# A change to a kernel

A Trainium2 kernel in raw Bass. Each change is traced through the code before it is run; then its result is given, and at the end why.

## The inputs

From the reference program:

~~~python
D_MODEL = 1024
BATCH = 1
SEQ = 1024
DEPTH = 2
DEC_BATCH = 8
DEC_SEQ = 8
PAST_LEN = 256
PAGE_SIZE = 128
N_A_LAYERS = DEPTH // 2
N_B_LAYERS = DEPTH - N_A_LAYERS
CONV_W = 3
D_FF = 4 * D_MODEL
N_HEADS = 16
N_KV = 4
HEAD_DIM = D_MODEL // N_HEADS
GROUP = N_HEADS // N_KV
N_BRANCH = 3
L_CMP = 32
L_SEL = 64
N_SEL = 8
WINDOW = 512
Q_BLOCK = 128
EPS = 1e-6
NEG = -1e30
FORCE = 1e4
kernel_name = 'yoco_shortconv_nsa_step'
_drawn_inputs = setup_inputs
def setup_inputs(seed: int = 0) -> dict:
    key = jax.random.key(seed)
    ks = jax.random.split(key, 24)
    n_pages = PAST_LEN // PAGE_SIZE
    n_used = DEC_BATCH * n_pages
    n_pool = n_used + n_used // 4
    w_buf = min(WINDOW, PAST_LEN)
    row = (2, N_KV, HEAD_DIM)
    def w(k, shape, fan_in):
        return jax.random.normal(k, shape, jnp.float32) * fan_in ** -0.5
    def gain(k, shape):
        return 1.0 + 0.02 * jax.random.normal(k, shape, jnp.float32)
    page_table = jax.random.permutation(ks[0], n_pool)[:n_used].reshape(DEC_BATCH, n_pages).astype(jnp.int32)
    return {
        'x_prompt': jax.random.normal(ks[1], (BATCH, SEQ, D_MODEL), jnp.float32),
        'x_sample': jax.random.normal(ks[2], (DEC_BATCH, DEC_SEQ, D_MODEL), jnp.float32),
        'cache_cmp_kv': jax.random.normal(ks[3], (n_pool, PAGE_SIZE) + row, jnp.float32),
        'cache_slc_kv': jax.random.normal(ks[4], (n_pool, PAGE_SIZE) + row, jnp.float32),
        'cache_win_kv': jax.random.normal(ks[5], (DEC_BATCH, w_buf) + row, jnp.float32),
        'state_conv': jax.random.normal(ks[6], (N_A_LAYERS, DEC_BATCH, CONV_W - 1, D_MODEL), jnp.float32),
        'page_table': page_table,
        'norm1': gain(ks[7], (DEPTH, D_MODEL)),
        'a_w_in': w(ks[8], (N_A_LAYERS, D_MODEL, 3 * D_MODEL), D_MODEL),
        'a_conv_w': w(ks[9], (N_A_LAYERS, CONV_W, D_MODEL), CONV_W),
        'a_w_out': w(ks[10], (N_A_LAYERS, D_MODEL, D_MODEL), D_MODEL),
        'kv_norm': gain(ks[11], (D_MODEL,)),
        'w_kv': w(ks[12], (D_MODEL, N_BRANCH * 2 * N_KV * HEAD_DIM), D_MODEL),
        'kc_norm': gain(ks[13], (HEAD_DIM,)),
        'ks_norm': gain(ks[14], (HEAD_DIM,)),
        'kw_norm': gain(ks[15], (HEAD_DIM,)),
        'b_w_qg': w(ks[16], (N_B_LAYERS, D_MODEL, N_HEADS * HEAD_DIM + N_HEADS * N_BRANCH), D_MODEL),
        'b_q_norm': gain(ks[17], (N_B_LAYERS, HEAD_DIM)),
        'b_w_o': w(ks[18], (N_B_LAYERS, N_HEADS * HEAD_DIM, D_MODEL), N_HEADS * HEAD_DIM),
        'norm2': gain(ks[19], (DEPTH, D_MODEL)),
        'w_up': w(ks[20], (DEPTH, D_MODEL, D_FF), D_MODEL),
        'w_down': w(ks[21], (DEPTH, D_FF, D_MODEL), D_FF),
    }
def setup_inputs(seed=0):
    import zlib
    import numpy as np
    out = dict(_drawn_inputs(seed))
    spreads = {}
    factors = {'kv_norm': 2.798,
     'kc_norm': 105.416,
     'ks_norm': 14.281,
     'kw_norm': 42.524,
     'b_q_norm': 8.0,
     'norm2': 2.824,
     'cache_cmp_kv': 5.678}
    for name, (base, spread) in spreads.items():
        noise = np.random.default_rng([zlib.crc32(name.encode()), seed]).standard_normal(out[name].shape)
        drawn = base * np.exp(spread * noise) if base else spread * noise
        out[name] = __import__('jax').numpy.asarray(drawn.astype(out[name].dtype))
    for name, factor in factors.items():
        out[name] = (out[name] * factor).astype(out[name].dtype)
    return out
~~~

## The kernel

This version passes the check below. Parts that the changes do not touch are left out, as marked.

~~~python
from contextlib import ExitStack
import concourse.bass as bass
import concourse.mybir as mybir
import numpy as np
F32 = mybir.dt.float32
F32R = mybir.dt.float32r
BF16 = mybir.dt.bfloat16
I32 = mybir.dt.int32
ALU = mybir.AluOpType
ACT = mybir.ActivationFunctionType
AX = mybir.AxisListType
P = 128
D = 1024
KC = D // P
TP, TS = 1024, 64
PIECE = 364
T = 3 * PIECE
# ... lines 18 to 20 left out
NS = 8
PAST = 256
NH, NKV, HD = 16, 4, 64
# ... lines 24 to 45 left out
        self.eng, self.sem, self.done, self.start, self.it, self.step = eng, sem, 0, 0, None, 0
# ... lines 47 to 53 left out
        self.it, self.step, self.start = it, step, self.done
# ... lines 55 to 58 left out
        self.done, self.it = self.start + (last - first) * self.step, None
def sp_units(sp, st, lo, hi, looped=True):
# ... lines 61 to 83 left out
def pe_tile(pe, st, hi, lo, chunks, cols, m_set, slot, k_wait=None):
    for k in range(chunks):
        if k_wait is not None:
# ... lines 87 to 94 left out
def pe_unit(pe, st, u, m, slot, stage=None):
# ... lines 96 to 98 left out
    k_wait = None if stage is None else (lambda k: pe.wait_ge(st.h_ready, KC * stage + k + 1))
# ... lines 100 to 112 left out
def dve_recip(dve, st, n):
    dve.wait_ge(st.rt_ready, 3 * n + 3)
    dve.reciprocal(st.rs[:, 0:T], st.rs[:, 0:T]).then_inc(st.rs_ready, 1)
# ... lines 116 to 134 left out
def pool_sumsq(pool, st, n, wait):
    base = 15 * n
    for k in range(KC):
        wait(k)
        if k == 0:
            pool.tensor_tensor(st.sqacc[:, 0:T], st.x[:, 0, 0:T], st.x[:, 0, 0:T], ALU.mult).then_inc(st.sq_sum, 1)
            pool.wait_ge(st.sq_sum, base + 1)
            continue
        pool.tensor_tensor(st.sq[:, 0:T], st.x[:, k, 0:T], st.x[:, k, 0:T], ALU.mult).then_inc(st.sq_sum, 1)
        pool.wait_ge(st.sq_sum, base + 2 * k)
        pool.tensor_tensor(st.sqacc[:, 0:T], st.sqacc[:, 0:T], st.sq[:, 0:T], ALU.add).then_inc(st.sq_sum, 1)
# ... lines 146 to 166 left out
def dve_conv(dve, st):
    w = st.convw
    def body(it, first):
        for j in range(6):
# ... lines 171 to 182 left out
            elif j % 3 == 1:
                dve.wait_ge(st.acc_ready, u + 1)
                dve.wait_ge(st.acc_free, u)
                if not first or par:
                    dve.wait_ge(st.pool_u, 4 * c)
                dve.tensor_tensor(three(st.u0), acc, three(st.cgs), ALU.mult).then_inc(st.acc_free, 1)
            else:
                ue = st.uext[:, par, :]
                us = ue[:, TP + 2:TP + 2 + NS * 10].rearrange("p (s t) -> p s t", t=10)
                zs = st.z[:, TP:TP + TS].rearrange("p (s t) -> p s t", t=8)
# ... lines 193 to 198 left out
                for i in (1, 0):
                    dve.wait_ge(st.conv_z, n0 + (2 if i else 4))
                    dve.scalar_tensor_tensor(out=st.z[:, 0:TP], in0=ue[:, i:TP + i], scalar=cw[i],
                                             in1=st.z[:, 0:TP], op0=ALU.mult, op1=ALU.add).then_inc(st.conv_z, 1)
                    dve.scalar_tensor_tensor(out=zs, in0=us[:, :, i:8 + i], scalar=cw[i],
                                             in1=zs, op0=ALU.mult, op1=ALU.add).then_inc(st.conv_z, 1)
# ... lines 205 to 211 left out
def pool_conv(pool, st):
    def body(it, first):
        for par in range(2):
            c = it * 2 + par
            ue = st.uext[:, par, :]
            us = ue[:, TP + 2:TP + 2 + NS * 10].rearrange("p (s t) -> p s t", t=10)
            if first and par == 0:
                pool.wait_ge(st.rs_ready, 1)
            if not first:
# ... lines 221 to 226 left out
            u0s, rss = (v[:, TP:TP + TS].rearrange("p (s t) -> p s t", t=8) for v in (st.u0, st.rs))
# ... lines 228 to 234 left out
            pool.tensor_tensor(yz, yz, st.rs[:, 0:T], ALU.mult).then_inc(st.yz_ready, 1)
# ... lines 236 to 248 left out
def dve_add(dve, st, u0, m0):
    with dve.Fori(0, 4) as it:
        for j in range(2):
            dve_split_w(dve, st, it * 2 + (u0 + j + 1), (j + 1) % 2)
            dve.wait_ge(st.acc_ready, it * 2 + (m0 + j + 1))
            x = three(st.x[:, bass.ds(it * 2 + j, 1), 0:T], True)
            dve.tensor_tensor(x, st.acc[:, 3 * j:3 * j + 3, 0:PIECE], x, ALU.add).then_inc(st.acc_free, 1)
def pe_mlp(pe, st, u0, m0, h0, stage, norm):
# ... lines 257 to 263 stand in the diff
            for half in range(2):
                m = 4 + (j - 4) * 2 + half
                pe.wait_ge(st.acc_free, s * MLP_M + (m0 + m - 1))
# ... lines 267 to 273 left out
def act_mlp(act, st, u0, m0, h0, norm):
    def body(s, first, last):
        for j in range(8):
            if first and j == 0:
# ... lines 278 to 280 left out
            elif not (first and j == 1) and not (last and j == 7):
# ... lines 282 to 293 left out
def dve_mlp(dve, st, u0, m0, h0, norm):
    def body(s, first, last):
        for j in range(8):
            if first and j == 0:
# ... lines 298 to 300 left out
            elif not (first and j == 1) and not (last and j == 7):
# ... lines 302 to 313 left out
            else:
                for half in range(2):
# ... lines 316 to 318 left out
                    x = three(st.x[:, m - 4, 0:T])
                    dve.tensor_tensor(x, st.acc[:, 3 * (m % 2):3 * (m % 2) + 3, 0:PIECE], x, ALU.add).then_inc(
# ... lines 321 to 325 left out
def three(a, whole=False):
    if whole:
        a = a.rearrange("p a t -> p (a t)")
    return a[:, 0:T].rearrange("p (n t) -> p n t", t=PIECE)
TILES = 9
ROWS = [P] * 8 + [TS]
# ... lines 332 to 335 left out
def pe_rows(pe, st):
    pe.wait_ge(st.sq_sum, 15 * 3)
    for i in range(TILES):
# ... lines 339 to 345 stand in the diff
                  stop=(n == 2 * NS - 1)).then_inc(st.cc_used, 1)
    def second(q):
        r, i = divmod(q, TILES)
        kind, rows = rows_kind(r), ROWS[i]
        if kind == "raw" and i < 8:
# ... lines 351 to 353 left out
            if i == 0 and r == 1:
                pe.wait_ge(st.pool_out, 1)
            pe.matmul(st.aux[:, r, 0:GC], st.pool_p[:, 28 - 4 * i:28 - 4 * i + P], st.krow[:, q % 3, :],
                      start=(i == 0), stop=(i == 7)).then_inc(st.pooled, 1)
        elif kind == "k":
            n = tr_index(q)
            pe.wait_ge(st.kn_ready, kn_index(q) + 1)
            if n < 2:
                pe.wait_ge(st.pool_out, 3)
            else:
                pe.wait_ge(st.kt_evac, n - 1)
            for g in range(NKV):
                ins = pe.transpose(st.aux[0:HD, n % 2, g * rows:(g + 1) * rows],
                                   st.kn[0:rows, q % 3, g * HD:(g + 1) * HD], st.ident[0:rows, 0:rows])
            ins.then_inc(st.kt_ready, 1)
    for q in range(N_G * TILES + 2):
        if q < N_G * TILES:
# ... lines 371 to 376 left out
            for k in range(KC):
# ... lines 378 to 382 left out
                    ins = pe.matmul(st.acc[0:rows, q % 6, 0:cols], h[:, k, i * P:i * P + rows], w[:, k, 0:cols],
                                    start=(k == 0 and n_pass == 0), stop=(k == KC - 1 and n_pass == 2))
# ... lines 385 to 390 stand in the diff
    act.wait_ge(st.row_ss, 1)
    act.activation(st.rrow[:, :], st.aux[:, 0, 0:18].rearrange("p (i b) -> p i b", b=2)[:, :, 0], ACT.Sqrt,
# ... lines 393 to 429 left out
    def kt(q):
        r, i = divmod(q, TILES)
        if rows_kind(r) == "k":
            n, rows = tr_index(q), ROWS[i]
            act.wait_ge(st.kt_ready, n + 1)
            act.activation(st.kt[:, r // 2 - 1, :, i * P:i * P + rows],
                           st.aux[0:HD, n % 2, 0:NKV * rows].rearrange("p (g t) -> p g t", g=NKV),
# ... lines 437 to 449 left out
def dve_rows(dve, st):
# ... lines 451 to 460 left out
    def squares(q):
        r, i = divmod(q, TILES)
        if rows_kind(r) in ("k", "q"):
# ... lines 464 to 468 left out
            dve.tensor_reduce(st.kss[0:rows, q % 3, :], st.ksq[0:rows, :].rearrange("p (g d) -> p g d", d=HD),
                              AX.X, ALU.add).then_inc(st.k_ss, 1)
            dve.wait_ge(st.k_ss, n + 1)
    def norm(q):
        r, i = divmod(q, TILES)
        if rows_kind(r) in ("k", "q"):
# ... lines 475 to 494 left out
            dve.tensor_tensor(out.rearrange("p (g d) -> p g d", d=HD), kn0,
                              st.rgain[0:rows, gain, :].unsqueeze(1).to_broadcast([rows, NKV, HD]),
# ... lines 497 to 505 stand in the diff
            for r in range(2):
                dve.wait_ge(st.pooled, 8 * r + 8)
                dve.tensor_copy(st.means[:, 0, r * GC:(r + 1) * GC], st.aux[:, r, 0:GC]).then_inc(st.pool_out, 1)
# ... lines 509 to 515 left out
    for n, rows in ((0, P), (8, TS)):
        g = st.gates[0:rows, n:(8 if n == 0 else 9), :]
        dve.tensor_scalar(g, g, 1.0, None, ALU.add).then_inc(st.gate, 1)
# ... lines 519 to 521 left out
def row_stores(q):
# ... lines 523 to 527 left out
    if r >= 4:
        n = NS if i == 8 else int(i >= 4)
    return n, "kn" if kind == "k" else "v" if kind == "v" and i < 8 else "krow"
def sp_rows(sp, st):
# ... lines 532 to 543 left out
    for n in range(2 * NS):
        if n >= 4:
            sp.wait_ge(st.cc_used, n - 3)
        sp.dma_start(st.cc[:, n % 4, :], page(sp, st, st.cmp_pool, n)).then_inc(st.cc_in[n % 4], 16)
    sp.dma_start(st.x_spill, st.x[:, :, :]).then_inc(st.spilled, 16)
    for r in range(N_G):
        if r + 1 < N_G:
            load(r + 1)
        for i in range(TILES):
# ... lines 553 to 565 left out
            sem = st.v_out if sem is None else sem[q % 3]
# ... lines 567 to 571 left out
            else:
                for s in range(NS):
                    sp.dma_start(st.s_win[s, PAST - 8:PAST, c:c + GC], src[8 * s:8 * s + 8, :]).then_inc(sem, 16)
class Stores:
    def __init__(self, st):
        self.st, self.before = st, {}
        n = {"kn": [0] * 3, "krow": [0] * 3}
        for q in range(N_G * TILES):
            self.before[q] = {w: tuple(v) for w, v in n.items()}
            k, w = row_stores(q)
# ... lines 582 to 588 stand in the diff
    items = [("qt", 0, 0), ("qt", 0, 1), ("cmp", 0), ("pct", 0), ("pcv", 0)]
# ... lines 590 to 609 stand in the diff
    def __init__(self):
        self.items = schedule()
        self.index = {it: n for n, it in enumerate(self.items)}
        self.units = [it for it in self.items if it[0] in ("u", "su")]
        self.unit = {it: n for n, it in enumerate(self.units)}
        self.pieces, self.first, self.upto = [], {}, {}
        for it in self.units:
            self.first[it] = len(self.pieces)
            blocks = [(j, b) for j in range(self.n_heads(it)) for b in range(self.blocks(it))]
            for c in range(0, len(blocks), 4):
                self.pieces.append(blocks[c:c + 4])
            self.upto[it] = len(self.pieces)
        self.groups = []
        for it in self.units:
            g = self.group_key(it)
            if not self.groups or self.groups[-1] != g:
# ... lines 626 to 631 stand in the diff
                self.last_s[it[1]] = n
    @staticmethod
    def n_heads(it):
# ... lines 635 to 639 left out
    def blocks(it):
        if it[0] == "su":
# ... lines 642 to 646 left out
def heads(st, i):
    if i < 8:
        return lambda h: st.qt[:, i % 2, h, :]
    return lambda h: st.q2h[:, h, :]
def taken(st, eng, n):
    eng.wait_ge(st.set_free[n % 2], n // 2 + 1)
def pe_attention(pe, st, plan):
    def scores(n, it):
        kind, i = it[0], it[1]
        if n >= 2:
            taken(st, pe, n - 2)
# ... lines 658 to 661 left out
        rows = ROWS[i] if kind not in ("su",) else P
        if kind == "qt":
# ... lines 664 to 668 left out
        elif kind == "cmp":
            for half in range(1 if i == 8 else 2):
                taken(st, pe, plan.index[("qt", i, half)])
# ... lines 672 to 680 left out
        elif kind == "pct":
# ... lines 682 to 685 left out
        elif kind == "pcv":
            taken(st, pe, plan.index[("pct", i)])
            nj, vc = (4, st.vc_p) if i < 8 else (8, st.vc_s)
            w = D // nj
            for j in range(nj):
# ... lines 691 to 697 stand in the diff
        elif kind == "u":
            br = it[3]
            nb, b0 = plan.blocks(it), plan.first_block(it)
            masked = br == 0 and i >= 4
            if masked and it[2] == 0:
                taken(st, pe, plan.index[("sel", i)])
# ... lines 704 to 732 left out
        ins.then_inc(st.s_ready, 1)
    def transposes(it):
        taken(st, pe, plan.index[it])
        p = st.p[:, plan.unit[it] % 2, :]
        stride = heads_at_once(it[1])[1] if it[0] == "u" else 0
        for pc in range(plan.first[it], plan.upto[it]):
# ... lines 739 to 741 left out
            for k, (j, b) in enumerate(plan.pieces[pc]):
                w = 8 if it[0] == "su" and b == 2 else P
                ins = pe.transpose(bank[0:w, k * P:(k + 1) * P], p[:, j * stride + b * P:j * stride + b * P + w],
                                   st.ident[:, :])
            ins.then_inc(st.pt_ready, 1)
    def products(it):
        group = plan.group[plan.group_key(it)]
        ob = st.aux[:, group % 2, :]
        if group >= 2:
            pe.wait_ge(st.o_free, group - 1)
        for pc in range(plan.first[it], plan.upto[it]):
            pe.wait_ge(st.pt_taken[pc % 2], pc // 2 + 1)
            pt = st.pt[:, plan.unit[it] % 2, (pc - plan.first[it]) * 512:(pc - plan.first[it] + 1) * 512]
            if it[0] == "u":
                br = it[3]
                for k, (j, b) in enumerate(plan.pieces[pc]):
                    h = it[2] + j
                    col = (br * 4 + h % 4) * HD
                    ins = pe.matmul(ob[:, col:col + HD], pt[:, k * P:(k + 1) * P],
                                    st.v[:, br, plan.first_block(it) + b, (h // 4) * HD:(h // 4 + 1) * HD],
                                    start=(b == 0), stop=(b == plan.blocks(it) - 1))
            else:
                s, br = it[1:]
                for g in range(NKV):
                    for j in range(3):
                        w = 8 if j == 2 else P
                        v = (st.vnew[:, s % 2, br, g * HD:(g + 1) * HD] if j == 2
                             else st.vcc[:, s % 2, br, j, g * HD:(g + 1) * HD])
                        ins = pe.matmul(ob[32 * g:32 * g + 32, br * HD:(br + 1) * HD],
                                        pt[0:w, j * P + 32 * g:j * P + 32 * g + 32], v,
                                        start=(j == 0), stop=(j == 2))
            ins.then_inc(st.pv_done, 1)
    before, before2 = None, None
# ... lines 775 to 781 stand in the diff
        if before is not None:
            transposes(before)
        if before2 is not None:
            products(before2)
        before, before2 = (it if it[0] in ("u", "su") else None), before
def take_pieces(eng, copy, st, plan, it, parity):
    un = plan.unit[it]
    for pc in range(plan.first[it], plan.upto[it]):
        if pc % 2 != parity:
            continue
        eng.wait_ge(st.pt_ready, pc + 1)
        if un >= 2:
            eng.wait_ge(st.pv_done, plan.upto[plan.units[un - 2]])
        a, w = (pc - plan.first[it]) * 512, len(plan.pieces[pc]) * P
        if it[0] == "su":
# ... lines 797 to 800 left out
def act_attention(act, st, plan):
    def copy(out, src):
        return act.activation(out, src, ACT.Copy)
    before, exp_due = None, {}
    for n, it in enumerate(plan.items):
        if it == LAST:
# ... lines 807 to 815 left out
        rows = ROWS[i] if kind != "su" else P
        if kind == "cmp":
            exp_due[min(n + 2, plan.index[("pct", i)])] = i
        elif kind != "pcv":
            act.wait_ge(st.s_ready, n + 1)
        if kind == "qt":
            if i >= 2 and it[2] == 0:
                act.wait_ge(st.s_ready, plan.last_s[i - 2] + 1)
            if i == 8:
                copy(st.q2h[:, :, :], s[0:HD, :].rearrange("p (h t) -> p h t", t=TS))
                copy(st.q2[:, :, :].rearrange("p s (h t) -> p s h t", t=8),
                     s[0:HD, :].rearrange("p (h s t) -> p s h t", h=NH, s=NS)).then_inc(free, 1)
            else:
                copy(st.qt[:, i % 2, 8 * it[2]:8 * it[2] + 8, :],
# ... lines 830 to 832 left out
        elif kind == "pct":
            w = (4 if i < 8 else 8) * rows
            copy(st.q[:, i, 0:w], s[:, 0:w]).then_inc(free, 1)
        elif kind == "ot":
            act.activation(st.hhi[:, :, i * P:i * P + rows],
                           s[:, 0:KC * rows].rearrange("p (c t) -> p c t", c=KC), ACT.Copy).then_inc(st.ot_hi, 1)
        elif kind in ("u", "su"):
            un = plan.unit[it]
            if un >= 2:
                act.wait_ge(st.pt_ready, plan.upto[plan.units[un - 2]])
            group = plan.group[plan.group_key(it)]
            if group >= 2:
                act.wait_ge(st.o_free, group - 1)
            act.wait_ge(st.max_ready, un + 1)
            w = PAST + 8 if kind == "su" else plan.blocks(it) * P
            for j in range(plan.n_heads(it)):
                a = j * heads_at_once(i)[1] if kind == "u" else 0
                col = it[2] if kind == "su" else it[3] * 4 + it[2] % 4 + j
                ins = act.activation(st.p[:, un % 2, a:a + w], s[:, a:a + w], ACT.Exp,
                                     bias=st.nmax[:, un % 4, j:j + 1], accum_out=st.sums[:, group % 2, col:col + 1])
            ins.then_inc(free, 1)
        if before is not None:
            take_pieces(act, copy, st, plan, before, 1)
        before = it if kind in ("u", "su") else None
def pool_attention(pool, st, plan):
# ... lines 858 to 881 left out
    def due_add(group, key):
        pool.wait_ge(st.o_free, group + 1)
        if key[0] == "p":
            i, g = key[1:]
            t = st.comb[:, :]
            o = st.oacc[:, i % 2, g * GC:(g + 1) * GC]
            pool.tensor_tensor(st.comb2[:, :], t[:, 0:GC], t[:, GC:2 * GC], ALU.add).then_inc(st.comb_used, 1)
            pool.wait_ge(st.comb_used, group + 1)
# ... lines 890 to 900 stand in the diff
            i, last = it[1], plan.index[("pct", it[1])]
            order += [(n + 0.5, less_max, (i,)), (min(n + 2, last) + (0.5 if n + 2 < last else -0.4), only_valid, (i,)),
                      (min(n + 3, last) + (0.5 if n + 3 < last else -0.3), over_sum, (i,)),
# ... lines 904 to 913 stand in the diff
        for g in range(NKV):
            ins = pe.transpose(st.aux[0:HD, w, g * rows:(g + 1) * rows], st.kn[0:rows, w, g * HD:(g + 1) * HD],
# ... lines 916 to 922 left out
def prep_dve(dve, st):
# ... lines 924 to 928 left out
    for h in range(4):
        chain(dve.tensor_copy(st.vc_p[32 * h:32 * h + 32, :, h * HD:(h + 1) * HD],
                              st.means[32 * h:32 * h + 32, 0, GC:2 * GC].rearrange("p (g d) -> p g d", d=HD)))
    for h in range(2):
        chain(dve.tensor_copy(st.vc_s[64 * h:64 * h + 64, :, h * HD:(h + 1) * HD],
                              st.means[64 * h:64 * h + 64, 1, GC:2 * GC].rearrange("p (g d) -> p g d", d=HD)))
    for w, rows in ((0, 32), (1, 64)):
        m = st.means[0:rows, w, 0:GC]
        chain(dve.tensor_tensor(st.ksq[0:rows, :], m, m, ALU.mult))
        dve.tensor_reduce(st.kss[0:rows, w, :], st.ksq[0:rows, :].rearrange("p (g d) -> p g d", d=HD), AX.X,
                          ALU.add).then_inc(st.prep_ss, 1)
# ... lines 940 to 949 left out
        src = st.aux[0:HD, w, 0:NKV * rows].rearrange("p (g n) -> p g n", g=NKV)
# ... lines 951 to 955 left out
def dve_attention(dve, st, plan):
    def sums(i):
# ... lines 958 to 961 left out
        dve.tensor_reduce(c, pc, AX.X, ALU.add).then_inc(st.c_sum, 1)
# ... lines 963 to 967 left out
    def choose(i):
        n = i - 4
        dve.wait_ge(st.pc_step, 3 * i + 3)
        if n:
            dve.wait_ge(st.s_ready, plan.index[("sel", i - 1)] + 1)
# ... lines 973 to 976 left out
        dve.tensor_reduce(st.pairs[:, :], st.pc[:, 0:512].rearrange("p (m b) -> p m b", b=2), AX.X,
                          ALU.add).then_inc(st.imp_read, 1)
# ... lines 979 to 981 left out
        chain(dve.tensor_reduce(st.imp[:, :, :], st.pairs[:, :].rearrange("p (g h b) -> p g b h", g=4, h=4), AX.X,
                                ALU.add))
        chain(dve.tensor_tensor(st.imp[:, :, :], st.imp[:, :, :],
                                st.keep[:, n, :].unsqueeze(1).to_broadcast([P, 4, 16]), ALU.mult))
        chain(dve.tensor_tensor(st.imp[:, :, :], st.imp[:, :, :],
                                st.force[:, n, :].unsqueeze(1).to_broadcast([P, 4, 16]), ALU.add))
# ... lines 988 to 994 left out
    def combine(group):
        key = plan.groups[group]
        dve.wait_ge(st.pv_done, plan.upto[plan.last_unit[key]])
        if group:
            dve.wait_ge(st.comb_used, group)
        w = 8 if key[0] == "p" else 2
        rec, coef = st.rec[:, 0:w], st.coef[:, 0:w]
        dve.reciprocal(rec, st.sums[:, group % 2, 0:w]).then_inc(st.coef_step, 1)
        dve.wait_ge(st.coef_step, 2 * group + 1)
        if w == 8:
            i, g = key[1:]
            gate = st.gates[:, i, :].rearrange("p (h b) -> p b h", b=3)[:, 1:3, 4 * g:4 * g + 4]
            dve.tensor_tensor(coef.rearrange("p (b h) -> p b h", b=2), rec.rearrange("p (b h) -> p b h", b=2), gate,
                              ALU.mult).then_inc(st.coef_step, 1)
        else:
            if key[1] == 0:
                dve.wait_ge(st.gs_in, 16 * NH)
            dve.tensor_tensor(coef, rec, st.gs[:, key[1], 1:3], ALU.mult).then_inc(st.coef_step, 1)
        dve.wait_ge(st.coef_step, 2 * group + 2)
        dve.tensor_tensor(st.comb[:, 0:w * HD].rearrange("p (u d) -> p u d", d=HD),
                          st.aux[:, group % 2, 0:w * HD].rearrange("p (u d) -> p u d", d=HD),
                          coef.unsqueeze(2).to_broadcast([P, w, HD]), ALU.mult).then_inc(st.o_free, 1)
        dve.wait_ge(st.o_free, group + 1)
    due = {}
    for n, it in enumerate(plan.items):
        if it[0] == "cmp":
            due.setdefault(min(n + 3, plan.index[("pct", it[1])]), []).append((sums, it[1]))
            if 4 <= it[1] < 8:
                due.setdefault(n + 5, []).append((choose, it[1]))
    for g, key in enumerate(plan.groups):
        due.setdefault(min(plan.index[plan.last_unit[key]] + 4, plan.index[LAST]), []).append((combine, g))
    before = None
    for n in range(len(plan.items)):
        if plan.items[n] == LAST:
# ... lines 1029 to 1032 left out
        it = plan.items[n]
        kind, i = it[0], it[1]
        s, free = st.sets[n % 2], st.set_free[n % 2]
        rows = ROWS[i] if kind != "su" else P
        if kind in ("u", "su", "cmp", "pcv"):
            dve.wait_ge(st.s_ready, n + 1)
        if kind == "cmp":
            nk = 32 if i < 8 else 64
            pc = st.pc[0:rows, 0:NH * nk].rearrange("p (h k) -> p h k", h=NH)
            if i:
                dve.wait_ge(st.s_ready, plan.index[("pct", i - 1)] + 1)
            add = (st.cadd_p[:, i, :] if i < 8 else st.cadd_s[0:rows, :]).unsqueeze(1).to_broadcast([rows, NH, nk])
            dve.tensor_tensor(pc, s[0:rows, 0:NH * nk].rearrange("p (h k) -> p h k", h=NH), add,
                              ALU.add).then_inc(free, 1)
            taken(st, dve, n)
            dve.tensor_reduce(st.cmax[0:rows, :], pc, AX.X, ALU.max).then_inc(st.c_max, 1)
        elif kind == "pcv":
            if i >= 2:
                dve.wait_ge(st.s_ready, plan.index[("ot", i - 2)] + 1)
            dve.tensor_copy(st.oacc[0:rows, i % 2, :], s[0:rows, :]).then_inc(free, 1)
        elif kind == "ot":
            dve.wait_ge(st.ot_hi, i + 1)
            cols = slice(i * P, i * P + rows)
            dve.tensor_tensor(st.hlo[:, :, cols], s[:, 0:KC * rows].rearrange("p (c t) -> p c t", c=KC),
                              st.hhi[:, :, cols].bitcast(F32), ALU.subtract).then_inc(free, 1)
        elif kind in ("u", "su"):
            un = plan.unit[it]
            if kind == "su":
                dve.tensor_tensor(s[:, PAST:PAST + 8], s[:, PAST:PAST + 8], st.smask[:, :], ALU.add).then_inc(
                    st.su_masked, 1)
                dve.wait_ge(st.su_masked, 2 * it[1] + it[2] + 1)
            w = PAST + 8 if kind == "su" else plan.blocks(it) * P
# ... lines 1065 to 1070 left out
        if before is not None:
            take_pieces(dve, dve.tensor_copy, st, plan, before, 0)
        before = it if kind in ("u", "su") else None
def sp_attention(sp, st, plan):
    sp.wait_ge(st.gate, 4)
    sp.dma_start(st.g_dram, st.gates[0:TS, 8, :]).then_inc(st.g_out, 16)
    for w in range(3):
        sp.wait_ge(st.krow_out[w], 16 * st.stores.total["krow"][w])
        sp.wait_ge(st.kn_out[w], 16 * st.stores.total["kn"][w])
    sp.wait_ge(st.v_out, 16 * V_STORES)
    sp.wait_ge(st.g_out, 16)
# ... lines 1082 to 1088 stand in the diff
            sp.wait_ge(st.pv_done, plan.upto[("su", s - 2, 1)])
        sem = st.sc_in[slot]
        for a in range(2):
            sp.dma_start(st.ktc[:, slot, 0, :, a * P:(a + 1) * P],
                         page(sp, st, st.slc_kt, 2 * s + a).rearrange("d (g t) -> d g t", g=NKV)).then_inc(sem, 16)
            sp.dma_start(st.vcc[:, slot, 0, a, :], page(sp, st, st.slc_v, 2 * s + a)).then_inc(sem, 16)
        sp.dma_start(st.ktc[:, slot, 1, :, :], st.win_kt[s]).then_inc(sem, 16)
# ... lines 1096 to 1108 stand in the diff
    r, i = divmod(q, TILES)
    return sum(TILES for s in range(r) if rows_kind(s) in ("k", "q")) + (i if rows_kind(r) in ("k", "q") else 0)
def tr_index(q):
    r, i = divmod(q, TILES)
    return sum(TILES for s in range(r) if rows_kind(s) == "k") + (i if rows_kind(r) == "k" else 0)
# ... lines 1114 to 1141 left out
def build(nc, w_units, w_rows, w_gate, xT, gains, convw, hist, rgain, cmp_pool, slc_kt, slc_v, win_kt, win_v,
          cache_win, page_table, ones, ident, causal, low, onehot, pool_p, pool_s, cadd_p, ok_p, cadd_s, ok_s,
          keep, force, smask, yT, p_cmp, p_slc, p_win, cstT, s_cmp, s_slc, s_win):
    with ExitStack() as ctx:
        class State:
            pass
        st = State()
        st.stores = Stores(st)
        plan = Plan()
        st.w_units, st.w_rows, st.w_gate = w_units, w_rows, w_gate
        st.cmp_pool, st.slc_kt, st.slc_v, st.win_kt, st.win_v = cmp_pool, slc_kt, slc_v, win_kt, win_v
        st.p_rows, st.s_rows, st.p_win, st.s_win = [p_cmp, p_slc], [s_cmp, s_slc], p_win, s_win
        st.x_spill = nc.dram_tensor("x_spill", [P, 8, T], F32, kind="Internal").ap()
        st.g_dram = nc.dram_tensor("g_dram", [TS, 48], F32, kind="Internal").ap()
        st.o_dram = nc.dram_tensor("o_dram", [TS, D], F32, kind="Internal").ap()
        top = [((nc.sbuf_base + 31) // 32) * 32]
        def at(name, shape, dt, offset):
            return nc.alloc_sbuf_tensor_at(name, shape, dt, offset=offset)
# ... lines 1160 to 1162 left out
        def own(name, shape, dt=F32):
            n = (2 if dt is BF16 else 4)
# ... lines 1165 to 1167 left out
        A, B, C, R, E = region(36864), region(2 * 8 * T * 4), region(51200), region(24576), region(31424)
        st.x = at("x", [P, 8, T], F32, A)
        st.q = at("q", [P, TILES, D], F32, A)
# ... lines 1171 to 1177 stand in the diff
        st.hidhi, st.hidlo = at("hidhi", [P, 4, T], F32R, C), at("hidlo", [P, 4, T], F32R, C + 4 * T * 4)
        st.kt = at("kt", [HD, 2, NKV, TP + TS], F32, C)
        st.v = at("v", [P, 2, 8, GC], F32, C + 34816)
        st.const_in = at("const_in", [P, 2, P], F32, C)
        st.onehot_in = at("onehot_in", [16, 16], F32, C + 1024)
        st.raw = at("raw", [P, 2, UNIT], F32, R)
        st.whi, st.wlo = at("whi", [P, 2, UNIT], F32R, R + 8192), at("wlo", [P, 2, UNIT], F32R, R + 16384)
        st.rraw = at("rraw", [P, KC, GC], F32, R)
        st.rhi, st.rlo = at("rhi", [P, KC, GC], F32R, R + 8192), at("rlo", [P, KC, GC], F32R, R + 16384)
        st.p = at("p", [P, 2, D], F32, R)
        st.pt = at("pt", [P, 2, D], F32, R + 8192)
        st.comb = at("comb", [P, 512], F32, R + 16384)
        st.comb2 = at("comb2", [P, GC], F32, R + 18432)
        st.vc_p = at("vc_p", [P, NKV, GC], F32, R + 19456)
        st.pairs = at("pairs", [P, 256], F32, R + 23552)
        W = 4384
        st.sqacc = at("sqacc", [P, 1152], F32, E)
        st.rs = at("rs", [P, T], F32, E + 4608)
        st.z = at("z", [P, T], F32, E + 4608 + W)
        st.sq = at("sq", [P, T], F32, E + 4608 + 2 * W)
        st.cgs = at("cgs", [P, T], F32, E + 4608 + 2 * W)
        st.u0 = at("u0", [P, T], F32, E + 4608 + 3 * W)
        st.uext = at("uext", [P, 2, 1108], F32, E + 4608 + 4 * W)
        st.r = at("r", [P, 2, T], F32, E + 4608 + 2 * W)
        st.r2 = at("r2", [P, 2, T], F32, E + 4608 + 4 * W)
        st.krow = at("krow", [P, 3, GC], F32, E + 4608)
        st.kn = at("kn", [P, 3, GC], F32, E + 7680)
        st.ksq = at("ksq", [P, GC], F32, E + 10752)
        st.kn0 = at("kn0", [P, GC], F32, E + 11776)
        st.kss = at("kss", [P, 3, NKV], F32, E + 12800)
        st.kroot = at("kroot", [P, 3, NKV], F32, E + 12864)
        st.krs = at("krs", [P, NKV], F32, E + 12928)
        st.means = at("means", [P, 2, 512], F32, E + 17760)
        st.rrow = at("rrow", [P, TILES], F32, E + 21856)
        st.nrrow = at("nrrow", [P, TILES], F32, E + 21920)
        st.cc = at("cc", [P, 4, 512], F32, E + 4608 + 4 * W)
        st.qt = at("qt", [HD, 2, NH, P], F32, E)
        st.q2, st.q2h = at("q2", [HD, NS, P], F32, E), at("q2h", [HD, NH, TS], F32, E + 4096)
        st.oacc = at("oacc", [P, 2, D], F32, E + 16384)
        st.pc = at("pc", [P, D], F32, E + 24576)
        st.vc_s = at("vc_s", [P, NKV, P], F32, E + 28672)
        st.ones, st.ident = own("ones", [P, P]), own("ident", [P, P])
        st.gains = own("gains", [P, 5, 8])
        st.convw = own("convw", [P, 8, 3])
        H = region(1088)
        st.hist, st.cst = at("hist", [P, 8, 16], F32, H), at("cst", [P, 8, 18], F32, H + 512)
        st.bias_t = at("bias_t", [16, NKV, P], BF16, H)
        st.eps, st.eps64 = own("eps", [P, 1]), own("eps64", [P, 1])
        st.gates = own("gates", [P, TILES, 48])
        st.rgain = own("rgain", [P, 4, HD])
        st.pool_p, st.pool_s = own("pool_p", [P, 28 + P]), own("pool_s", [P, 60 + P])
        st.identb, st.causal = own("identb", [P, P], BF16), own("causal", [P, P], BF16)
        st.low, st.onehot = own("low", [P, P], BF16), own("onehot", [16, 16], BF16)
        st.cadd_p, st.ok_p = own("cadd_p", [P, 8, 32]), own("ok_p", [P, 8, 32])
        st.cadd_s, st.ok_s = own("cadd_s", [TS, 64]), own("ok_s", [TS, 64])
        st.keep, st.force = own("keep", [P, 4, 16]), own("force", [P, 4, 16])
        st.smask = own("smask", [P, 8])
        st.kct_p, st.kct_s = own("kct_p", [HD, NKV, 32]), own("kct_s", [HD, NKV, 64])
        st.nmax, st.sums = own("nmax", [P, 4, 4]), own("sums", [P, 2, 8])
        st.cmax, st.csum = own("cmax", [P, NH]), own("csum", [P, NH])
        st.rec, st.coef = own("rec", [P, 8]), own("coef", [P, 8])
        st.gs = own("gs", [P, NS, 3])
        st.imp, st.left, st.bias = own("imp", [P, 4, 16]), own("left", [P, 4, 16]), own("bias", [P, 4, 16])
        st.top = own("top", [P, 4, 8])
        st.pages = own("pages", [1, 16], I32)
        st.acc = ctx.enter_context(nc.psum_tensor("acc", [P, 6, 512], F32))
        st.aux = ctx.enter_context(nc.psum_tensor("aux", [P, 2, 512], F32))
        st.sets = [st.acc[:, 2 * i:2 * i + 2, :].rearrange("p a n -> p (a n)") for i in range(2)]
        def sem(name):
            return ctx.enter_context(nc.semaphore(name))
        def sem_ring(name, n):
            return [sem(f"{name}{i}") for i in range(n)]
        st.w_hi, st.w_split, st.acc_ready = sem("w_hi"), sem("w_split"), sem("acc_ready")
        st.acc_free, st.h_hi, st.h_ready = sem("acc_free"), sem("h_hi"), sem("h_ready")
        st.sq_sum, st.ss_ready, st.rt_ready = sem("sq_sum"), sem("ss_ready"), sem("rt_ready")
        st.rs_ready, st.pool_u, st.conv_z = sem("rs_ready"), sem("pool_u"), sem("conv_z")
        st.cst_ready, st.yz_ready, st.sq_ready = sem("cst_ready"), sem("yz_ready"), sem("sq_ready")
        st.hid_hi, st.hid_ready, st.small = sem("hid_hi"), sem("hid_ready"), sem("small")
        st.zeroed, st.stored, st.tiny_done = sem("zeroed"), sem("stored"), sem("tiny_done")
        st.row_ss, st.row_root, st.row_rs0 = sem("row_ss"), sem("row_root"), sem("row_rs0")
        st.row_rs, st.row_evac, st.row_ready = sem("row_rs"), sem("row_evac"), sem("row_ready")
        st.r_raw, st.r_hi, st.r_lo = sem("r_raw"), sem("r_hi"), sem("r_lo")
        st.r_used, st.cc_used, st.pooled = sem("r_used"), sem("cc_used"), sem("pooled")
        st.pool_out, st.k_sq, st.k_ss = sem("pool_out"), sem("k_sq"), sem("k_ss")
        st.k_root, st.k_norm, st.kn_ready = sem("k_root"), sem("k_norm"), sem("kn_ready")
        st.kt_ready, st.kt_evac, st.v_out = sem("kt_ready"), sem("kt_evac"), sem("v_out")
        st.spilled, st.gate, st.prep_step = sem("spilled"), sem("gate"), sem("prep_step")
        st.prep_ss, st.prep_root, st.prep_kn = sem("prep_ss"), sem("prep_root"), sem("prep_kn")
        st.prep_t, st.prep, st.s_ready = sem("prep_t"), sem("prep"), sem("s_ready")
        st.pt_ready, st.pv_done, st.o_free = sem("pt_ready"), sem("pv_done"), sem("o_free")
        st.max_ready, st.su_masked, st.pc_step = sem("max_ready"), sem("su_masked"), sem("pc_step")
# ... lines 1269 to 1277 stand in the diff
        st.krow_out = sem_ring("krow_out", 3)
        st.kn_out = sem_ring("kn_out", 3)
        st.set_free = sem_ring("set_free", 2)
        st.pt_taken = sem_ring("pt_taken", 2)
        st.sc_in = sem_ring("sc_in", 2)
# ... lines 1283 to 1290 left out
        def _(sp):
# ... lines 1292 to 1296 left out
            sp.wait_ge(st.cst_ready, 8)
            sp.dma_start(cstT, st.cst[:]).then_inc(st.stored, 16)
            sp.dma_start(s_win[:, 0:PAST - 8, :], cache_win[:, 8:PAST, :]).then_inc(st.stored, 16)
# ... lines 1300 to 1305 stand in the diff
            sp.wait_ge(st.stored, 48)
        @block.gpsimd
# ... lines 1308 to 1336 left out
        def _(dve):
            for ins in (dve.memset(st.eps[:], EPS), dve.memset(st.eps64[:], HD * EPS),
                        dve.memset(st.sqacc[:, T:1152], 0.0), dve.memset(st.uext[:], 0.0),
                        dve.memset(st.z[:, TP:T], 0.0)):
# ... lines 1341 to 1358 left out
            dve.wait_ge(st.x_back, 16)
# ... lines 1360 to 1363 left out
        def _(pe):
            pe.wait_ge(st.small, small_done)
            pe_conv(pe, st)
            pe_add(pe, st, U_OUT, M_OUT, 1)
            pe_mlp(pe, st, U_MLP0, M_MLP0, 0, 2, 1)
# ... lines 1369 to 1375 stand in the diff
    if kind == "cols":
        k, m = w.shape[0] // P, w.shape[1] // P
        return w.reshape(k, P, m, P).transpose(2, 1, 0, 3).reshape(m, P, UNIT)
def w_all(a_w_in, a_w_out, w_up, w_down, b_w_o):
    w_in = units(np.asarray(a_w_in[0]), "cols")
    conv = np.stack([w_in[8:16], w_in[16:24], w_in[0:8]], 1).reshape(CONV_U, P, UNIT)
    parts = [conv, units(np.asarray(a_w_out[0]), "cols")]
    for layer in range(2):
        up = units(np.asarray(w_up[layer]), "cols").reshape(SLICES, 4, P, UNIT)
        down = np.asarray(w_down[layer]).reshape(SLICES, 4, P, 4, 256).transpose(0, 3, 2, 1, 4).reshape(SLICES, 4, P, UNIT)
        parts.append(np.concatenate([up, down], 1).reshape(SLICES * MLP_U, P, UNIT))
        if layer == 0:
            parts.append(units(np.asarray(b_w_o[0]), "cols"))
    return np.concatenate(parts)
def constants():
# ... lines 1391 to 1398 left out
    ok = (32 * (np.arange(32) + 1) - 1)[None, None] <= t.T[:, :, None]
    c["cadd_p"], c["ok_p"] = np.where(ok, 0, NEG), ok
    m = np.arange(TS)
    ok = m[None] // 8 == m[:, None] // 8
    c["cadd_s"], c["ok_s"] = np.where(ok, 0, NEG), ok
    cur, blk = (t[4:].T // 64)[:, :, None], np.arange(16)[None, None]
# ... lines 1405 to 1408 left out
    return {k: np.ascontiguousarray(v, dtype=np.float32) for k, v in c.items()}
def layout(x_prompt, x_sample, cache_cmp_kv, cache_slc_kv, cache_win_kv, state_conv, page_table, norm1, a_w_in,
# ... lines 1411 to 1417 left out
    x = np.zeros((D, T), x_prompt.dtype)
    x[:, 0:TP], x[:, TP:TP + TS] = x_prompt[0].T, x_sample.reshape(TS, D).T
    pages, w_qg = cache_cmp_kv.shape[0], b_w_qg[0]
    c = constants()
    ins = {
# ... lines 1423 to 1428 left out
        "hist": state_conv[0].reshape(2 * NS, KC, P).transpose(2, 1, 0),
# ... lines 1430 to 1434 left out
        "win_v": cache_win_kv[:, :, 1].reshape(NS, PAST, GC),
        "cache_win": cache_win_kv.reshape(NS, PAST, 2 * GC),
        "page_table": page_table.reshape(1, 2 * NS),
# ... lines 1438 to 1440 left out
    return {k: np.ascontiguousarray(v) for k, v in ins.items()}
OUTS = {"yT": (P, KC, T), "p_cmp": (TP, 512), "p_slc": (TP, 512), "p_win": (512, 512), "cstT": (P, KC, 18),
        "s_cmp": (TS, 512), "s_slc": (TS, 512), "s_win": (NS, PAST, 512)}
def results(r):
    y = r["yT"].transpose(1, 0, 2).reshape(D, T)
    cst = r["cstT"].transpose(2, 1, 0).reshape(18, D)
    row = (2, NKV, HD)
    return (y[:, 0:TP].T.reshape(1, TP, D), y[:, TP:TP + TS].T.reshape(NS, 8, D),
# ... lines 1449 to 1451 left out
def kernel(**inputs):
# ... lines 1453 to 1457 left out
    for name, a in ins.items():
        arrays[f"in_{name}_dram"] = a
        args.append(nc.dram_tensor(f"in_{name}_dram", a.shape, mybir.dt.from_np(a.dtype), kind="ExternalInput").ap())
    for name, shape in OUTS.items():
        args.append(nc.dram_tensor(f"out_{name}_dram", shape, F32, kind="ExternalOutput").ap())
# ... lines 1463 to 1465 left out
~~~

## The check

Each version is built for the chip and then run in the instruction-level simulator with its race detector on. The run must end, and the outputs must be finite and agree with the reference within bounds. A version can fail by a data race, a semaphore race, a deadlock, NaN or inf, wrong values, a read of memory that it has not written, or a refusal by the build. The simulator fills memory that was never written with NaN and refuses most reads of bytes that still belong to an earlier tile.

## Change 1, to the kernel above

~~~diff
--- before.py
+++ after.py
@@ -257,7 +257,7 @@
     def body(s, first):
         for j in range(4):
             pe_unit(pe, st, s * MLP_U + (u0 + j), s * MLP_M + (m0 + j), j % 2, stage if first and j == 0 else None)
-            if first and j == 1:
+            if first and j == 0:
                 pe_sumsq(pe, st, norm)
         for j in range(4, 8):
             pe.wait_ge(st.w_split, s * MLP_U + (u0 + j + 1))
@@ -339,7 +339,7 @@
         ins = pe.matmul(st.aux[:, 0, 2 * i:2 * i + 2], st.sqacc[:, i * P:(i + 1) * P], st.ones[:, 0:2],
                         start=True, stop=True)
     ins.then_inc(st.row_ss, 1)
-    for n in range(2 * NS):
+    def cached(n):
         pe.wait_ge(st.cc_in[n % 4], 16 * (n // 4) + 16)
         off = 60 - (8 * (n // 2) + 4 * (n % 2))
         pe.matmul(st.aux[:, 1, :], st.pool_s[:, off:off + P], st.cc[:, n % 4, :], start=(n == 0),
@@ -385,6 +385,9 @@
                 if i == 8 and k < KC - 1:
                     ins.then_inc(st.r_used, 1)
             ins.then_inc(st.row_ready, 1)
+        if q < NS:
+            cached(2 * q)
+            cached(2 * q + 1)
         if q >= 2:
             second(q - 2)
 def act_rows(act, st):
@@ -497,9 +500,10 @@
                               ALU.mult).then_inc(st.kn_ready, 1)
             dve.wait_ge(st.kn_ready, n + 1)
     split(0)
-    dve.wait_ge(st.cc_used, 2 * NS)
-    dve.tensor_copy(st.means[:, 1, :], st.aux[:, 1, :]).then_inc(st.pool_out, 1)
     for q in range(N_G * TILES + 1):
+        if q == TILES - 1:
+            dve.wait_ge(st.cc_used, 2 * NS)
+            dve.tensor_copy(st.means[:, 1, :], st.aux[:, 1, :]).then_inc(st.pool_out, 1)
         if q == N_KVG * TILES:
             dve_split_x(dve, st, 4, st.x, 3)
         if q == 2 * TILES + 1:
@@ -582,7 +586,7 @@
             if k and w != "v":
                 n[w][q % 3] += k
         self.total = {w: tuple(v) for w, v in n.items()}
-LAST = ("ot", TILES - 1)
+LAST = ("ot", 7)
 def heads_at_once(i):
     return (4, P * (i + 1)) if i < 2 else (2, 4 * P) if i < 4 else (1, 8 * P)
 def schedule():
@@ -590,20 +594,22 @@
     for i in range(8):
         n_heads = heads_at_once(i)[0]
         units = [("u", i, h, br) for g in range(NKV) for br in (1, 0) for h in range(4 * g, 4 * g + 4, n_heads)]
-        at = {8: (0, 1, 2, 4, 5, 7), 16: (1, 2, 4, 6, 9, 13), 32: (5, 6, 10, 8, 20, 26)}[len(units)]
+        if i < 7:
+            at = {8: (0, 1, 2, 4, 5, 7), 16: (1, 2, 4, 6, 9, 13), 32: (5, 6, 10, 8, 20, 26)}[len(units)]
+            after = [("qt", i + 1, 0), ("qt", i + 1, 1), ("cmp", i + 1), ("ot", i - 1), ("pct", i + 1), ("pcv", i + 1)]
+        else:
+            samples = [[("su", s, 0), ("su", s, 1)] for s in range(NS)]
+            after = [("qt", 8, 0), ("cmp", 8), ("ot", 6), ("pct", 8), ("pcv", 8)]
+            after += [x for s in samples for x in s] + [("ot", 8)]
+            at = (0, 3, 5, 6) + (7,) * 5 + (15,) * 4 + (23,) * 8 + (30,)
         between = {}
-        for n, it in zip(at, (("qt", i + 1, 0), ("qt", i + 1, 1), ("cmp", i + 1), ("ot", i - 1), ("pct", i + 1),
-                              ("pcv", i + 1))):
-            if it[1] >= 0 and it != ("qt", 8, 1):
+        for n, it in zip(at, after):
+            if it[1] >= 0:
                 between.setdefault(n, []).append(it)
         if i >= 4:
             between.setdefault(1, []).append(("sel", i))
         for n, unit in enumerate(units):
             items += [unit] + between.get(n, [])
-    for s in range(NS):
-        items += [("su", s, 0), ("su", s, 1)]
-        if s == 3:
-            items.append(("ot", 7))
     items.append(LAST)
     return items
 class Plan:
@@ -626,6 +632,7 @@
                 self.groups.append(g)
         self.group = {g: n for n, g in enumerate(self.groups)}
         self.last_unit = {self.group_key(it): it for it in self.units}
+        self.ot = [it[1] for it in self.items if it[0] == "ot"]
         self.last_s = {}
         for n, it in enumerate(self.items):
             if it[0] in ("u", "cmp"):
@@ -691,7 +698,10 @@
                 ins = pe.matmul(s[0:rows, j * w:(j + 1) * w], st.q[:, i, j * rows:(j + 1) * rows],
                                 vc[:, j if i < 8 else j // 2, :], start=True, stop=True)
         elif kind == "ot":
-            pe.wait_ge(st.o_added, 4 * (i + 1) if i < 8 else 33)
+            if i < 8:
+                pe.wait_ge(st.o_added, 4 * (i + 1))
+            else:
+                pe.wait_ge(st.s_added, 1)
             for c in range(KC):
                 ins = pe.transpose(s[:, c * rows:(c + 1) * rows], st.oacc[0:rows, i % 2, c * P:(c + 1) * P],
                                    st.ident[0:rows, 0:rows])
@@ -775,7 +785,8 @@
     for n, it in enumerate(plan.items):
         if it == LAST:
             transposes(before)
-            products(before2)
+            if before2 is not None:
+                products(before2)
             products(before)
             before, before2 = None, None
         scores(n, it)
@@ -890,11 +901,14 @@
             if g == 0:
                 taken(st, pool, plan.index[("pcv", i)])
             pool.tensor_tensor(o, o, st.comb2[:, :], ALU.add).then_inc(st.o_added, 1)
-            pool.wait_ge(st.o_added, group + 1)
+            pool.wait_ge(st.o_added, 4 * i + g + 1)
         else:
             s = key[1]
-            pool.tensor_tensor(st.osm[:, s, :], st.comb[:, 0:HD], st.comb[:, HD:2 * HD], ALU.add).then_inc(
+            pool.tensor_tensor(st.osm[:, s, 7 * P:7 * P + HD], st.comb[:, 0:HD], st.comb[:, HD:2 * HD], ALU.add).then_inc(
                 st.comb_used, 1)
+    def samples_add():
+        pool.wait_ge(st.osr_in, 16)
+        pool.tensor_tensor(st.oacc[0:TS, 0, :], st.oacc[0:TS, 0, :], st.osr[:, :], ALU.add).then_inc(st.s_added, 1)
     order = []
     for n, it in enumerate(plan.items):
         if it[0] == "cmp":
@@ -904,10 +918,9 @@
                       ((n + 5.5) if 4 <= i < 8 else min(n + 3, last) + (0.6 if n + 3 < last else -0.2), times_gate, (i,))]
     order += [(min(plan.index[plan.last_unit[key]] + 4.4, plan.index[LAST] - 0.1), due_add, (g, key))
               for g, key in enumerate(plan.groups)]
+    order.append((plan.index[("ot", 8)] - 0.5, samples_add, ()))
     for _, step, args in sorted(order, key=lambda x: x[0]):
         step(*args)
-    pool.wait_ge(st.osr_in, 16)
-    pool.tensor_tensor(st.oacc[0:TS, 0, :], st.oacc[0:TS, 0, :], st.osr[:, :], ALU.add).then_inc(st.o_added, 1)
 def prep_pe(pe, st):
     for w, rows in ((0, 32), (1, 64)):
         pe.wait_ge(st.prep_kn, w + 1)
@@ -1082,7 +1095,7 @@
     for h in range(NH):
         sp.dma_start(st.gs[8 * h:8 * h + 8, :, :],
                      st.g_dram.rearrange("(s t) (h b) -> h t s b", t=8, b=3)[h]).then_inc(st.gs_in, 16)
-    sp.wait_ge(st.s_ready, plan.index[("qt", 8, 0)] + 1)
+    sp.wait_ge(st.s_ready, max(plan.index[("qt", 7, 1)], plan.index[("pcv", 6)]) + 1)
     for s in range(NS):
         slot = s % 2
         if s >= 2:
@@ -1096,13 +1109,13 @@
         sp.dma_start(st.vcc[:, slot, 1, :, :], st.win_v[s].rearrange("(a p) c -> p a c", p=P)).then_inc(sem, 16)
         sp.dma_start(st.vnew[:, slot, 0, :], st.s_rows[1][8 * s:8 * s + 8, GC:2 * GC]).then_inc(sem, 16)
         sp.dma_start(st.vnew[:, slot, 1, :], st.s_win[s, PAST - 8:PAST, GC:2 * GC]).then_inc(sem, 16)
-    sp.wait_ge(st.comb_used, len(plan.groups))
+    sp.wait_ge(st.comb_used, plan.group[("s", NS - 1)] + 1)
     for h in range(NH):
         sp.dma_start(st.o_dram.rearrange("(s t) (h d) -> h t s d", t=8, d=HD)[h],
-                     st.osm[8 * h:8 * h + 8, :, :]).then_inc(st.osm_out, 16)
+                     st.osm[8 * h:8 * h + 8, :, 7 * P:7 * P + HD]).then_inc(st.osm_out, 16)
     sp.wait_ge(st.osm_out, 16 * NH)
     sp.dma_start(st.osr[:, :], st.o_dram).then_inc(st.osr_in, 16)
-    sp.wait_ge(st.o_added, 33)
+    sp.wait_ge(st.s_added, 1)
     sp.dma_start(st.x[:, :, :], st.x_spill).then_inc(st.x_back, 16)
 SC_LOADS = 8
 def kn_index(q):
@@ -1171,7 +1184,7 @@
         st.ktc = at("ktc", [HD, 2, 2, NKV, PAST], F32, A)
         st.vcc = at("vcc", [P, 2, 2, 2, GC], F32, A + 16384)
         st.vnew = at("vnew", [8, 2, 2, GC], F32, A + 24576)
-        st.osm = at("osm", [P, NS, HD], F32, A + 28672)
+        st.osm = at("osm", [P, 8, T], F32, B)
         st.osr = at("osr", [TS, D], F32, A + 32768)
         st.hhi, st.hlo = at("hhi", [P, 8, T], F32R, B), at("hlo", [P, 8, T], F32R, B + 8 * T * 4)
         st.yz = at("yz", [P, 8, T], F32, C)
@@ -1269,9 +1282,9 @@
         st.pc_exp, st.pc_ready, st.c_max = sem("pc_exp"), sem("pc_ready"), sem("c_max")
         st.c_sum, st.imp_read, st.imp_step = sem("c_sum"), sem("imp_read"), sem("imp_step")
         st.bias_ready, st.comb_used, st.o_added = sem("bias_ready"), sem("comb_used"), sem("o_added")
-        st.ot_hi, st.g_out, st.gs_in = sem("ot_hi"), sem("g_out"), sem("gs_in")
-        st.coef_step, st.osm_out, st.osr_in = sem("coef_step"), sem("osm_out"), sem("osr_in")
-        st.x_back = sem("x_back")
+        st.s_added, st.ot_hi, st.g_out = sem("s_added"), sem("ot_hi"), sem("g_out")
+        st.gs_in, st.coef_step, st.osm_out = sem("gs_in"), sem("coef_step"), sem("osm_out")
+        st.osr_in, st.x_back = sem("osr_in"), sem("x_back")
         st.w_raw = sem_ring("w_raw", 2)
         st.x_in = sem_ring("x_in", 8)
         st.cc_in = sem_ring("cc_in", 4)
@@ -1300,6 +1313,7 @@
             sp.wait_ge(st.small, small_done)
             sp_rows(sp, st)
             sp_attention(sp, st, plan)
+            sp.wait_ge(st.pt_ready, len(plan.pieces))
             sp_units(sp, st, U_WO, U_END)
             sp.wait_ge(st.acc_free, M_END)
             sp.dma_start(yT, st.x[:]).then_inc(st.stored, 16)
@@ -1369,7 +1383,7 @@
             pe_rows(pe, st)
             prep_pe(pe, st)
             pe_attention(pe, st, plan)
-            taken(st, pe, plan.index[("ot", 8)])
+            taken(st, pe, plan.index[LAST])
             pe_add(pe, st, U_WO, M_WO, None)
             pe_mlp(pe, st, U_MLP1, M_MLP1, 4 * SLICES, 5, 2)
 def units(w, kind):
~~~

### Trace

1. Hunks in order.
 - pe_mlp: `pe_sumsq` follows unit 0 instead of unit 1.
 - pe_rows: the 16 cc matmuls into aux bank 1 become `cached(n)`, two per q for q = 0..7 (`cc_in`, `cc_used`).
 - dve_rows: the copy of aux bank 1 to `means[:, 1]` moves to q = 8 (`pool_out`).
 - `LAST` becomes ("ot", 7); `schedule` puts qt/cmp/pct/pcv 8, all su items and ot 8 among tile 7's units.
 - Plan: new list `self.ot`.
 - pe_attention: ot 8 waits `s_added`, others `o_added`; `before2` may be None at LAST.
 - pool_attention: `o_added` count is 4*i+g+1; `osm` columns move; `samples_add` is placed before ot 8.
 - sp_attention: earlier start of sample loads, new `comb_used` count, `osm` slice, `s_added` before the x reload.
 - build: `osm` is laid over region B; semaphore `s_added`; SP waits `pt_ready` before the last weights; PE's final wait is on LAST.

2. pe_sumsq. Does the earlier place close a loop? It follows unit 0 on PE, and nothing of unit 1 is printed as its input. The bodies of `pe_sumsq` and the j == 0 branches are left out, so only this much can be said: PE meets the sum before unit 1, while ACT and DVE handle their special case at j == 0. No fault shows.

3. cached. Can SP's cc loop and PE's q loop block each other? SP load n waits `cc_used >= n-3`, the last needing 12. `cached(11)` is issued at q = 5, before `second(3)`. PE by then has run `second(0)` to `second(2)`, which need krow slots 0, 1, 2 at first use, so no store by SP is required. acc slots 0..5 are also at first use. `cached(11)` needs load 11, which needs `cc_used` 8, given by `cached(7)` at q = 3. SP gets through, then issues the stores that free krow slot 0.

4. aux bank 1. The group n = 0..15 ends at q = 7. The next writer is the pooled matmul of r = 1, i = 0, behind `pe.wait_ge(st.pool_out, 1)`, and DVE gives that count at q = 8. r = 0 pools in bank 0. Interleaved acc matmuls sit in other banks, and the Trainium skill's PSUM page confines what a starting matmul clears to its own bank and quadrants. This part holds.

5. The new schedule for i = 7. There are 32 units. `after` has 5 + 16 + 1 = 22 entries; `at` has 4 + 5 + 4 + 8 + 1 = 22. Result: u0 qt8, u1 sel7, u3 cmp8, u5 ot6, u6 pct8, u7 pcv8 su0 su1, u15 su2 su3, u23 su4..su7, u30 ot8, u31, then LAST = ot7. Eight units make one group g, so the su insertions fall on group boundaries and no group is split. Group numbers: p7,0 = 28, s0 = 29, s1 = 30, p7,1 = 31, s2 = 32, s3 = 33, p7,2 = 34, s4..s7 = 35..38, p7,3 = 39.

6. Counts that were tied to group order. `o_added` 4*i+g+1 gives 32 at p7,3; ot7 waits 32 and ot6 waits 28. `comb_used` rises once per group, and SP waits 38 + 1 = 39. These agree.

7. samples_add. With x = index of su(7,1), the s7 add has key x+4.4, u24..u30 are x+1..x+7, ot8 is x+8, and `samples_add` has key x+7.5. DVE combines s7 at x+4. PE issues the su7 products by iteration x+2. SP then moves osm to o_dram to osr, and the Pool engine adds. No loop through ot8 here.

8. Memory. ktc covers A..A+16384 (q 0..3), vcc to A+24576 (q 4, 5), vnew to A+28672 (q 6). Is q 6 finished? pcv6 and every earlier reader are covered by `max(plan.index[("qt", 7, 1)], plan.index[("pcv", 6)]) + 1`. osr covers q 8, read last by pcv8, long before s7. osm uses columns 896..959 of hhi's rows; ACT writes those only for ot7. PE issues ot7 after the `s_added` wait, which follows `osr_in` and the full `osm_out`. ot6 writes 768..895 and ot8 writes 1024..1087, so neither touches it.

9. qt8 on ACT writes q2 and q2h over E..E+8192, which is qt slot 0, used by tile 6. The wait `plan.last_s[i - 2] + 1` covers tile 6's last score. Tile 7 keeps slot 1.

10. ot order. ACT increments `ot_hi` once per ot item, so the order is now ot0..ot6, ot8, ot7. After ot6 the count is 7, after ot8 it is 8, and after ot7 it is 9. What does DVE wait for? The printed line is `dve.wait_ge(st.ot_hi, i + 1)`, and no hunk alters it. `self.ot` is built, but no changed line uses it. At ot8 DVE therefore waits for 9, where ACT can have given only 8.

11. Can ACT reach the ninth increment while DVE waits? After ot8 ACT meets u31 (x+9), with `act.wait_ge(st.max_ready, un + 1)`. The maximum of u31 belongs to the DVE unit branch, whose full lines are left out, so a second path is taken as proof. PE's ot7 is item x+10, and `scores` starts with `taken(st, pe, n - 2)`, which is item x+8 = ot8. The `free` increment for ot8 hangs on DVE's subtract, `ALU.subtract).then_inc(free, 1)`, which stands behind the `ot_hi` wait. ACT's ot7 needs `s_ready` n+1 from PE. The cycle is DVE ot8 -> ACT ot7 -> PE ot7 -> DVE ot8.

12. Could another increment lift `ot_hi` to 9? The printed code has one, on the ACT copy for kind "ot", and there are nine ot items. In the old order ot8 was ninth, so 9 was right. ot0..ot6 still match, so execution arrives at ot8 before anything goes wrong.

13. Remaining places. At LAST `before` is u31 and `before2` is None because ot8 is not a unit, and the guard handles that. SP's x reload after `s_added` overwrites A, whose su, pcv and osr readers are all done. Neither fails earlier.

14. Weighing. Row interleave, aliases and group counts hold in the printed lines. The `ot_hi` count at ot8 is certain on every schedule: DVE waits for 9 with 8 available, and the ninth needs DVE itself. The forecast is a deadlock in attention near the end of tile 7.

Verdict before the run: it deadlocks (chance of passing: 3 in 100).

### Result

The version deadlocked.

~~~text
DeadlockException: Deadlock detected!
simulate(): machine quiescent with 42 timeline(s) still parked — deadlock:
  core 0 I-1105: parked on SemWait { wait: SyncWait { sync_type: semaphore, id: 151, ant_name: Some("pt_ready"), wait_mode: sem_ge_imm, wait_value: Some(360), wait_reg: None }, receive_overhead_ns: 0 }
  core 0 I-1632: parked on SemWait { wait: SyncWait { sync_type: semaphore, id: 153, ant_name: Some("o_free"), wait_mode: sem_ge_imm, wait_value: Some(40), wait_reg: None }, receive_overhead_ns: 35 }
  core 0 I-18454: parked on SemWait { wait: SyncWait { sync_type: semaphore, id: 196, ant_name: Some("pt_taken0"), wait_mode: sem_ge_imm, wait_value: Some(179), wait_reg: None }, receive_overhead_ns: 29 }
[cut]
~~~

## Trying a fix

Steps 10 to 12 found it. DVE's `ot_hi` wait blocks PE at `pt_taken0` 179 (likely u30's piece 356), Pool at `o_free` 40 and SP's `pt_ready` 360; the list is cut before any `ot_hi` line. Each tile's count must follow its place in `plan.ot`.

~~~diff
--- before.py
+++ after.py
@@ -1065,5 +1065,5 @@
             dve.tensor_copy(st.oacc[0:rows, i % 2, :], s[0:rows, :]).then_inc(free, 1)
         elif kind == "ot":
-            dve.wait_ge(st.ot_hi, i + 1)
+            dve.wait_ge(st.ot_hi, plan.ot.index(i) + 1)
             cols = slice(i * P, i * P + rows)
             dve.tensor_tensor(st.hlo[:, :, cols], s[:, 0:KC * rows].rearrange("p (c t) -> p c t", c=KC),
~~~

Tiles 0 to 6 keep counts 1 to 7, tile 8 waits for 8 and tile 7 for 9, so each wait matches its own ACT copy. DVE then frees the set and takes the pieces of u30. What remains is what the deadlock hid: left-out code at `LAST`, and the reuse of regions A, B and R after the samples. The printed waits order these, so a pass is the more likely result. Chance of passing: 88 in 100.

The patched version passed the check.

The run confirms the count: the deadlock is gone, and no second fault showed in the simulator; the patched version was not run on a chip. The patch cures the fault and gives up nothing, neither overlap nor a part of the change. Where the forecast says that DVE "takes the pieces of u30", DVE takes the even ones and ACT the odd. Where it says that the printed waits order the reuse of the regions, it says too much for region R: the code that splits the weights into `whi` and `wlo`, over `pt` and `comb`, is left out, and there only the pass speaks for the order. The printed lines show no other place to mend. The run tested all hunks together, so it proves none of them alone.

## Why change 1 failed

The rule comes from the code: a wait on a shared semaphore must count far enough to cover the increment it needs, and must not count one that can only come after the wait itself has passed. The earlier kernel had the last tile's "ot" item last, so tile order and item order were the same and `i + 1` was right. On a chip the wait could not be met either, so it would hang (not run).

The trace in hindsight. The forecast was right. Step 10 decided it, and step 12 shows why no other increment helps. Step 11's loop holds by the code, but PE parks sooner than the edge it names: in the products of u30, before ot7's `taken`. Step 11 set aside the u31 maximum because its lines are left out, and step 2 rested on left-out lines too. Pool's wait for `o_free` 40 belongs to group 39 of step 5, whose add is sorted after `samples_add`, so `samples_add` was passed. This agrees with steps 3, 4 and 7, which found no earlier block. The patched version's pass agrees with the memory overlays of steps 8 and 9 and with the early `pe_sumsq` of step 2.

To carry over. When a change reorders items that share one counting semaphore, recompute every wait whose count is written from an item's number, and compare it with that item's place in the new order of increments.
